# A change to a kernel

A Trainium2 kernel in Tile. Each change is traced through the code before it is run; then its result is given, and at the end why.

## The inputs

From the reference program:

~~~python
D_MODEL = 1024
BATCH = 1
SEQ = 1024
DEPTH = 2
DEC_BATCH = 8
DEC_SEQ = 1
PAST_LEN = 8192
PAGE_SIZE = 128
N_EVEN = (DEPTH + 1) // 2
N_ODD = DEPTH // 2
HGRN_WIDTH = D_MODEL // 2
HGRN_EXPAND = 128
HGRN_HEADS = HGRN_WIDTH // HGRN_EXPAND
HGRN_DK = HGRN_EXPAND
HGRN_DV = HGRN_WIDTH // HGRN_HEADS
HGRN_CHUNK = 64
CONF_WIDTH = D_MODEL - HGRN_WIDTH
CONF_KERNEL = 31
SC_WIDTH = D_MODEL
SC_KERNEL = 3
D_FF = 256 * math.ceil(8 * D_MODEL / 3 / 256)
EVEN_IN = 4 * HGRN_WIDTH + 2 * CONF_WIDTH
ALPHA = (2 * DEPTH) ** 0.25
BETA = (8 * DEPTH) ** -0.25
LN_EPS = 1e-5
RMS_EPS = 1e-6
kernel_name = "hgrn2_conformer_shortconv_hybrid_step"
_drawn_inputs = setup_inputs
def setup_inputs(seed: int = 0) -> dict:
    key = jax.random.key(seed)
    ks = jax.random.split(key, 32)
    nrm = lambda k, shp, s: jax.random.normal(k, shp, jnp.float32) * s
    d = D_MODEL
    even_col_scale = jnp.concatenate([
        jnp.ones((2 * HGRN_WIDTH,)), jnp.full((HGRN_WIDTH,), BETA), jnp.ones((HGRN_WIDTH,)),
        jnp.full((CONF_WIDTH,), BETA), jnp.ones((CONF_WIDTH,))]).astype(jnp.float32)
    sc_col_scale = jnp.concatenate([jnp.ones((2 * SC_WIDTH,)), jnp.full((SC_WIDTH,), BETA)]).astype(jnp.float32)
    return {
        "x_prompt": nrm(ks[0], (BATCH, SEQ, d), 1.0),
        "x_sample": nrm(ks[1], (DEC_BATCH, DEC_SEQ, d), 1.0),
        "state_hgrn": nrm(ks[2], (N_EVEN, DEC_BATCH, HGRN_HEADS, HGRN_DK, HGRN_DV), 0.3),
        "state_conf": nrm(ks[3], (N_EVEN, DEC_BATCH, CONF_KERNEL - 1, CONF_WIDTH), 0.5),
        "state_sconv": nrm(ks[4], (N_ODD, DEC_BATCH, SC_KERNEL - 1, SC_WIDTH), 0.5),
        "w_in_even": nrm(ks[5], (N_EVEN, d, EVEN_IN), d ** -0.5) * even_col_scale,
        "w_out_even": nrm(ks[6], (N_EVEN, HGRN_WIDTH + CONF_WIDTH, d), (HGRN_WIDTH + CONF_WIDTH) ** -0.5 * BETA),
        "hgrn_lb_logits": nrm(ks[7], (N_EVEN, HGRN_WIDTH), 0.1),
        "hgrn_gnorm_w": 1.0 + nrm(ks[8], (N_EVEN, HGRN_DV), 0.05),
        "conf_dw_w": nrm(ks[9], (N_EVEN, CONF_KERNEL, CONF_WIDTH), CONF_KERNEL ** -0.5),
        "conf_dw_b": nrm(ks[10], (N_EVEN, CONF_WIDTH), 0.02),
        "conf_ln_w": 1.0 + nrm(ks[11], (N_EVEN, CONF_WIDTH), 0.05),
        "conf_ln_b": nrm(ks[12], (N_EVEN, CONF_WIDTH), 0.02),
        "sc_w_in": nrm(ks[13], (N_ODD, d, 3 * SC_WIDTH), d ** -0.5) * sc_col_scale,
        "sc_conv_w": nrm(ks[14], (N_ODD, SC_KERNEL, SC_WIDTH), SC_KERNEL ** -0.5),
        "sc_w_out": nrm(ks[15], (N_ODD, SC_WIDTH, d), SC_WIDTH ** -0.5 * BETA),
        "ffn_w1": nrm(ks[16], (DEPTH, d, D_FF), d ** -0.5),
        "ffn_w3": nrm(ks[17], (DEPTH, d, D_FF), d ** -0.5 * BETA),
        "ffn_w2": nrm(ks[18], (DEPTH, D_FF, d), D_FF ** -0.5 * BETA),
        "ln_mix_w": 1.0 + nrm(ks[19], (DEPTH, d), 0.05),
        "ln_mix_b": nrm(ks[20], (DEPTH, d), 0.02),
        "ln_ffn_w": 1.0 + nrm(ks[21], (DEPTH, d), 0.05),
        "ln_ffn_b": nrm(ks[22], (DEPTH, d), 0.02),
    }
def setup_inputs(seed=0):
    import zlib
    import numpy as np
    out = dict(_drawn_inputs(seed))
    spreads = {}
    factors = {'hgrn_gnorm_w': 4.875, 'conf_dw_b': 3.933, 'conf_ln_w': 4.021, 'conf_ln_b': 8.0}
    for name, (base, spread) in spreads.items():
        noise = np.random.default_rng([zlib.crc32(name.encode()), seed]).standard_normal(out[name].shape)
        drawn = base * np.exp(spread * noise) if base else spread * noise
        out[name] = __import__('jax').numpy.asarray(drawn.astype(out[name].dtype))
    for name, factor in factors.items():
        out[name] = (out[name] * factor).astype(out[name].dtype)
    return out
~~~

## The kernel

This version passes the check below.

~~~python
from contextlib import ExitStack
import numpy as np
import concourse.bass as bass
import concourse.tile as tile
from concourse import mybir
from concourse._compat import with_exitstack
F32 = mybir.dt.float32
F32R = mybir.dt.float32r
U8 = mybir.dt.uint8
AF = mybir.ActivationFunctionType
ALU = mybir.AluOpType
PSUM = bass.MemoryType.PSUM
P = 128
D = 1024
SEQ = 1024
NS = 8
T = SEQ + NS
CH = ((0, 384), (384, 768), (768, 1032))
NK = D // P
DFF = 2816
NF = DFF // P
ALPHA = 4.0 ** 0.25
LN_EPS = 1e-5
RMS_EPS = 1e-6
DK = 128
KW = 31
O_BUFS = 8
W_BUFS = 3
SM_BUFS = 3
H_BUFS = 16
SL_BUFS = 6
R_BUFS = 4
WARM = 16
NFIRST = 3
M1 = 2
HD_BUFS = 12
HB_BUFS = 18
HC_BUFS = 24
TP_BUFS = 4
LATER = 1500
DVE_AFFINE = (0,)
DVE_AFFINE_LAST = (5, 6, 7)
SCRIPT = ("S00 C00 X1 C20 S10 C10 S20 G20 C30 S30 X2 C0b S0b G00 G30 G10 L0 Y0 S1b C1b P0 N0 S2b U U U "
          "U C2b S3b D C3b U U U U G01 D G21 G3b G11 L1 G02 G12 G22 R1 L2 Y1 P1 Y2 R2 N1 P2 N2")
NEARLY = 4 * SCRIPT.count("D")
LEVELS = (1, 2, 4, 8, 16, 32, 64)
V_LNMW, V_LNMB, V_LNFW, V_LNFB = 0, 16, 32, 48
V_DWB, V_CLW, V_CLB, V_GN, V_LB, V_SC, V_DW = 64, 68, 72, 76, 77, 81, 105
NV = V_DW + KW * 4
@with_exitstack
def trunk(ctx: ExitStack, tc: tile.TileContext, xT, win0, wout0, win1, wout1, w1, w3, w2, vecs, sh, scf, ssc,
          masks, eye, yT, hp, cp_o, sp_o, hs, cs_o, ss_o):
    nc = tc.nc
    VE, SC, GP, PE = nc.vector, nc.scalar, nc.gpsimd, nc.tensor
    const = ctx.enter_context(tc.tile_pool(name="const", bufs=1))
    big = ctx.enter_context(tc.tile_pool(name="big", bufs=1))
    lnp = ctx.enter_context(tc.tile_pool(name="lnp", bufs=2))
    wsp = ctx.enter_context(tc.tile_pool(name="wsp", bufs=W_BUFS))
    mmp = ctx.enter_context(tc.tile_pool(name="mmp", bufs=8 - SM_BUFS, space=PSUM))
    smp = ctx.enter_context(tc.tile_pool(name="smp", bufs=SM_BUFS, space=PSUM))
    r0, r2 = (big.tile([P, NK, CH[c][1] - CH[c][0]], F32, name=f"r{c}") for c in (0, 2))
    rc = [r0, None, r2]
    ut = r2.rearrange("p k t -> p (k t)")
    hid = []
    X = [[big.tile([P, 4, 384], F32R, name=f"x{c}{n}") for n in ("ha", "hb", "la", "lb")] for c in (0, 1)]
    x2h = big.tile([P, NK, CH[2][1] - CH[2][0]], F32R, name="x2h")
    x2l = big.tile([P, NK, CH[2][1] - CH[2][0]], F32R, name="x2l")
    def xp(k, c):
        if c == 2:
            return x2h[:, k, :], x2l[:, k, :]
        return X[c][k // 4][:, k % 4, :], X[c][2 + k // 4][:, k % 4, :]
    def load_r(c):
        a, b = CH[c]
        if c == 1:
            rc[1] = big.tile([P, NK, 384], F32, name="r1")
        nc.sync.dma_start(rc[c], xT[:, NK * a:NK * b].rearrange("p (k t) -> p k t", k=NK))
    def load_x(c, n):
        a, b = CH[c]
        src = xT[:, NK * a:NK * b].rearrange("p (k t) -> p k t", k=NK)
        for k in range(0, NK, n):
            if c == 0:
                raw = rc[0][:, k:k + n]
            else:
                raw = wsp.tile([P, NK * P], F32, name="raw", bufs=R_BUFS)
                raw = raw[:, :n * (b - a)].rearrange("p (k t) -> p k t", k=n)
            nc.sync.dma_start(raw, src[:, k:k + n, :])
            for j in range(n):
                split(*xp(k + j, c), raw[:, j])
            yield
    def split(hi, lo, src):
        SC.copy(hi, src)
        VE.tensor_tensor(lo, src, hi.bitcast(F32), ALU.subtract)
    wpools = [wsp]
    def unit_tiles():
        pool = wpools.pop(0)
        wpools.append(pool)
        raw = pool.tile([P, NK * P], F32, name="raw", bufs=R_BUFS if pool is wsp else W_BUFS)
        return raw.rearrange("p (k f) -> p k f", f=P), *(pool.tile([P, NK, P], F32R, name=n, bufs=W_BUFS) for n in ("wh", "wl"))
    def load_unit(src, kt, n=NK):
        raw, wh, wl = unit_tiles()
        src = src.rearrange("p (k f) -> p k f", f=P)
        for k in range(0, kt, n):
            e = min(k + n, kt)
            nc.sync.dma_start(raw[:, k:e], src[:, k:e])
            split(wh[:, k:e], wl[:, k:e], raw[:, k:e])
        return wh, wl, kt
    def mm(unit, c, parts=None):
        wh, wl, kt = unit
        ps = mmp.tile([P, 512], F32, name="mm")[:, :CH[c][1] - CH[c][0]]
        for k in range(kt):
            h, l = (parts or xp)(k, c)
            PE.matmul(ps, wl[:, k, :], h, start=k == 0, stop=False)
            PE.matmul(ps, wh[:, k, :], l, start=False, stop=False)
            PE.matmul(ps, wh[:, k, :], h, start=False, stop=k == kt - 1)
        return ps
    on1k = const.tile([P, P], F32, name="on1k")
    VE.memset(on1k, 1.0 / D)
    warm = smp.tile([P, 512], F32, name="sm")
    for _ in range(WARM):
        PE.matmul(warm[:, :P], on1k, on1k, start=True, stop=True)
    first_x = load_x(0, 2)
    next(first_x)
    first_unit = [load_unit(win0[4], NK, 4)]
    for _ in first_x:
        pass
    vec = const.tile([P, NV], F32, name="vec")
    nc.gpsimd.dma_start(vec, vecs)
    ident = const.tile([P, P], F32, name="ident")
    nc.gpsimd.dma_start(ident, eye)
    layer0 = ctx.enter_context(ExitStack())
    own = layer0.enter_context(tc.tile_pool(name="own", bufs=1))
    mk = own.tile([P, 7, 192], U8, name="mk")
    mkd = own.tile([P, 384], U8, name="mkd")
    mraw = big.tile([P, 8, 64], F32, name="mraw", tag="r1")
    nc.gpsimd.dma_start(mraw, masks)
    on512 = own.tile([P, P], F32, name="on512")
    VE.memset(on512, 1.0 / 512)
    ones = const.tile([P, 1], F32, name="ones")
    VE.memset(ones, 1.0)
    mhalf = const.tile([P, 8], F32, name="mhalf")
    VE.memset(mhalf, -0.5)
    GP.tensor_copy(mk.rearrange("p l (c i) -> p l c i", i=64),
                   mraw[:, 0:7, :].unsqueeze(2).broadcast_to([P, 7, 3, 64]))
    GP.tensor_copy(mkd.rearrange("p (c i) -> p c i", i=P), ident.unsqueeze(1).broadcast_to([P, 3, P]))
    lbl = vec[:, V_LB:V_LB + 4]
    lb = const.tile([P, 4], F32, name="lb")
    oml = const.tile([P, 4], F32, name="oml")
    lbt = const.tile([P, 4], F32, name="lbt")
    VE.tensor_tensor(lb, lbl, lbl, ALU.subtract)
    SC.activation(lbt, lb, AF.Exp)
    VE.reciprocal(lb, lbt)
    VE.tensor_tensor(lbt, lb, lbt, ALU.mult)
    VE.tensor_tensor(lb, lbt, lbt, ALU.subtract)
    VE.tensor_scalar(oml, lb, -1.0, 1.0, ALU.mult, ALU.add)
    def col(i):
        return vec[:, i:i + 1]
    def rsqrt_small(dst, src, scale, eps, n, p=P):
        VE.tensor_scalar(dst, src, scale, eps, ALU.mult, ALU.add)
        GP.tensor_tensor(dst, dst, mhalf[:p, :n], ALU.pow)
    steps = []
    def tick():
        if steps and next(steps[0], steps) is steps:
            steps.pop(0)
    def finish():
        while steps:
            tick()
    def begin(g):
        steps.append(g)
        if len(steps) == 1:
            tick()
    def normalise(pairs, w, onesm, denom, last=False):
        acc = lnp.tile([P, 2, 384], F32, name="acc")
        mu = smp.tile([P, 512], F32, name="sm")[:, :w]
        n = len(pairs) - last
        VE.tensor_tensor(acc[:, :, :w], pairs[0], pairs[1], ALU.add)
        for v2 in pairs[2:n]:
            VE.tensor_tensor(acc[:, :, :w], acc[:, :, :w], v2, ALU.add)
        VE.tensor_tensor(acc[:, 0, :w], acc[:, 0, :w], acc[:, 1, :w], ALU.add)
        PE.matmul(mu, onesm, acc[:, 0, :w], start=True, stop=not last)
        if last:
            VE.tensor_tensor(acc[:, 1, :w], pairs[-1][:, 0], pairs[-1][:, 1], ALU.add)
            PE.matmul(mu, onesm, acc[:, 1, :w], start=False, stop=True)
        yield
        nb = 4 if w == 384 else 3
        bw = w // nb
        st = smp.tile([P, 512], F32, name="sm")
        rs = lnp.tile([P, 4], F32, name="rs")
        acc2 = lnp.tile([P, 2, 384], F32, name="acc")
        for j, v2 in enumerate(pairs):
            VE.tensor_tensor(v2, v2, mu.unsqueeze(1).broadcast_to([P, 2, w]), ALU.subtract)
            if j == 0:
                sq = acc2
            elif last and j == 2:
                sq = lnp.tile([P, 2, 384], F32, name="acc")
            else:
                sq = lnp.tile([P, 2, 384], F32, name="sq", bufs=1)
            SC.square(sq[:, :, :w], v2)
            if j and not last:
                VE.tensor_tensor(acc2[:, :, :w], acc2[:, :, :w], sq[:, :, :w], ALU.add)
            if last or j == len(pairs) - 1:
                z = sq if last else acc2
                VE.tensor_tensor(z[:, 0, :w], z[:, 0, :w], z[:, 1, :w], ALU.add)
                for i in range(nb):
                    k = 4 * i + j if last else i
                    PE.matmul(st[:bw, k:k + 1], z[:, 0, i * bw:(i + 1) * bw], ones, start=True, stop=True)
        var = st[:bw, :nb]
        if last:
            var = rs[:bw, :nb]
            VE.tensor_reduce(var, st[:bw, :4 * nb].rearrange("p (i j) -> p i j", j=4), mybir.AxisListType.X, ALU.add)
        rsqrt_small(rs[:bw, :nb], var, 1.0 / denom, LN_EPS, nb, bw)
        yield
        pb = smp.tile([P, 512], F32, name="sm")[:, :w]
        for i in range(nb):
            PE.matmul(pb[:, i * bw:(i + 1) * bw], rs[:bw, i:i + 1].broadcast_to([bw, P]), ident[:bw, :bw],
                      start=True, stop=True)
        for j, v2 in enumerate(pairs):
            VE.tensor_tensor(v2, v2, pb.unsqueeze(1).broadcast_to([P, 2, w]), ALU.mult)
            if j % 2:
                yield
    def layer_norm(c, wi, bi, out=None):
        a, b = CH[c]
        view = rc[c]
        last = out is not None and c == 2
        yield from normalise([view[:, j:j + 2, :] for j in range(0, NK, 2)], b - a, on1k, D, last)
        for k in range(NK):
            v = view[:, k, :]
            if k in (DVE_AFFINE_LAST if last else DVE_AFFINE):
                VE.tensor_scalar(v, v, col(wi + k), col(bi + k), ALU.mult, ALU.add)
            else:
                SC.activation(v, v, AF.Identity, bias=col(bi + k), scale=col(wi + k))
            if out is None:
                split(*xp(k, c), v)
            elif k % 2:
                nc.sync.dma_start(out[:, NK * a:NK * b].rearrange("p (k t) -> p k t", k=NK)[:, k - 1:k + 1, :],
                                  view[:, k - 1:k + 1, :])
            if k % 2:
                yield
    def residual(m, c, ps, first):
        v = rc[c][:, m, :]
        if first:
            VE.scalar_tensor_tensor(v, v, ALPHA, ps, ALU.mult, ALU.add)
        else:
            VE.tensor_tensor(v, v, ps, ALU.add)
    def out_proj(wsrc, chunks):
        for m in range(NK):
            u = load_unit(wsrc[m], NK)
            for c in chunks:
                residual(m, c, mm(u, c), True)
            tick()
    def ffn_up(tile_of, l, m, chunks, put, table=True):
        sl = {}
        u = load_unit(w1[l, m], NK)
        for c in chunks:
            s = tile_of(CH[c][1] - CH[c][0])
            ps = mm(u, c)
            if table:
                SC.activation(s, ps, AF.Silu)
            else:
                SC.activation(s, ps, AF.Sigmoid)
                VE.tensor_tensor(s, ps, s, ALU.mult)
            sl[c] = s
        tick()
        u = load_unit(w3[l, m], NK)
        for c in chunks:
            s = sl[c]
            VE.tensor_tensor(s, mm(u, c), s, ALU.mult)
            split(*put(m, c), s)
        tick()
    def ffn_down(l, ms, chunks, get, first):
        n = len(ms)
        for m in range(NK):
            u = load_unit(w2[l, m][:, ms[0] * P:(ms[0] + n) * P], n)
            for c in chunks:
                ps = mm(u, c, lambda k, c: get(ms[k], c))
                residual(m, c, ps, c in first)
    with tc.tile_pool(name="hg", bufs=1) as hg, tc.tile_pool(name="hg2", bufs=2) as hg2:
        S_end = hg.tile([P, 4, P], F32, name="S_end")
        sc_bufs = [hg.tile([P, 384], F32, name=f"sc{i}") for i in range(2)]
        for t in sc_bufs:
            VE.memset(t, 0.0)
        uhist = hg.tile([P, 4, 30], F32, name="uhist")
        ctile = {}
        uts_used = {1: [], 2: []}
        otile = {}
        def hgrn(h, g, f, q, k, v):
            nch = 2 if g == 2 else 3
            W = nch * P
            sc_buf = sc_bufs[h % 2]
            fp, qp, kp = f[:, :W], q[:, :W], k[:, :W]
            ps = smp.tile([P, 512], F32, name="sm")
            for c in range(nch):
                s = slice(c * P, (c + 1) * P)
                PE.matmul(ps[:, s], kp[:, s], qp[:, s], start=True, stop=True)
            VE.copy_predicated(sc_buf[:, :W], mkd[:, :W], ps[:, :W])
            VE.tensor_tensor(qp, qp, fp, ALU.mult)
            tots = hg.tile([P, 384], F32, name="tots")
            tot, off = fp, 0
            for li, hh in enumerate(LEVELS):
                nb = W // (2 * hh)
                ps = smp.tile([P, 512], F32, name="sm")
                sr = P - hh if hh >= 8 else P
                for c in range(nch):
                    qr = qp[:, c * P:(c + 1) * P].rearrange("p (b two i) -> p b two i", two=2, i=hh)[:, :, 1, :]
                    PE.matmul(ps[:sr, c * 64:(c + 1) * 64].rearrange("p (b i) -> p b i", i=hh),
                              kp[:, c * P:c * P + sr], qr, start=True, stop=True)
                if hh == 64:
                    SC.copy(sc_buf[0:64, :W].rearrange("p (c t) -> p c t", c=nch)[:, :, 64:P],
                            ps[0:64, :W // 2].rearrange("p (c t) -> p c t", c=nch))
                else:
                    dst = sc_buf[:sr, :W].rearrange("p (b two i) -> p b two i", two=2, i=hh)[:, :, 1, :]
                    VE.copy_predicated(dst, mk[:sr, li, :W // 2].rearrange("p (b i) -> p b i", i=hh),
                                       ps[:sr, :W // 2].rearrange("p (b i) -> p b i", i=hh))
                t2 = tot.rearrange("p (b two) -> p b two", two=2)
                q4 = qp.rearrange("p (b two i) -> p b two i", two=2, i=hh)[:, :, 1, :]
                k4 = kp.rearrange("p (b two i) -> p b two i", two=2, i=hh)[:, :, 0, :]
                VE.tensor_tensor(q4, q4, t2[:, :, 0:1].broadcast_to([P, nb, hh]), ALU.mult)
                VE.tensor_tensor(k4, k4, t2[:, :, 1:2].broadcast_to([P, nb, hh]), ALU.mult)
                ntot = tots[:, off:off + nb]
                VE.tensor_tensor(ntot, t2[:, :, 0], t2[:, :, 1], ALU.mult)
                tot, off = ntot, off + nb
            Vt = hg.tile([P, 3, P], F32, name="Vt", bufs=2)
            Kt = hg.tile([P, 3, P], F32, name="Kt", bufs=2)
            for src, dst in ((v, Vt), (kp, Kt)):
                ps = smp.tile([P, 512], F32, name="sm")
                for c in range(nch):
                    PE.transpose(ps[:, c * P:(c + 1) * P], src[:, c * P:(c + 1) * P], ident)
                SC.copy(dst[:, :nch, :], ps[:, :W].rearrange("p (c k) -> p c k", k=P))
            Ss = hg.tile([P, 3, P], F32, name="Ss", bufs=2)
            ps = smp.tile([P, 512], F32, name="sm")
            for c in range(nch):
                PE.matmul(ps[:, c * P:(c + 1) * P], Kt[:, c, :], Vt[:, c, :], start=True, stop=True)
            S_prev = S_end[:, h, :]
            prev = None if g == 0 else S_prev
            for c in range(nch):
                u = ps[:, c * P:(c + 1) * P]
                dst = Ss[:, c, :]
                if prev is None:
                    SC.copy(dst, u)
                else:
                    VE.scalar_tensor_tensor(dst, prev, tot[:, c:c + 1], u, ALU.mult, ALU.add)
                prev = dst
            o = hg.tile([P, 384], F32, name="o", bufs=O_BUFS)
            rs = hg2.tile([P, 6], F32, name="hrs")
            po = smp.tile([P, 512], F32, name="sm")
            for c in range(nch):
                s = slice(c * P, (c + 1) * P)
                S0 = Ss[:, c - 1, :] if c else (None if g == 0 else S_prev)
                PE.matmul(po[:, s], sc_buf[:, s], Vt[:, c, :], start=True, stop=S0 is None)
                if S0 is not None:
                    PE.matmul(po[:, s], qp[:, s], S0, start=False, stop=True)
                osq = hg2.tile([P, P], F32, name="osq")
                SC.activation(osq, po[:, s], AF.Square, accum_out=rs[:, c:c + 1])
            SC.copy(o[:, :W], po[:, :W])
            rsqrt_small(rs[:, :nch], rs[:, :nch], 1.0 / P, RMS_EPS, nch)
            for c in range(nch):
                s = slice(c * P, (c + 1) * P)
                SC.activation(o[:, s], o[:, s], AF.Copy, scale=rs[:, c:c + 1])
            SC.copy(S_prev, Ss[:, nch - 1, :])
            if g == 2:
                nc.sync.dma_start(hp[h], S_prev)
                fs, qs, ks, vs = (z[:, W:W + NS] for z in (f, q, k, v))
                ps = smp.tile([P, 512], F32, name="sm")
                PE.transpose(ps[:NS, 0:P], vs, ident)
                PE.transpose(ps[:NS, P:2 * P], ks, ident)
                kv = hg.tile([NS, 2, P], F32, name="kv")
                SC.copy(kv, ps[:NS, 0:2 * P].rearrange("p (a k) -> p a k", k=P))
                po = smp.tile([P, 512], F32, name="sm")
                osm = o[:, W:W + NS]
                for b0 in range(0, NS, 4):
                    bs = slice(b0, b0 + 4)
                    vm = hg.tile([NS, 4, P], F32, name="vm")
                    S0t = hg.tile([P, 4, P], F32, name="S0t")
                    nc.sync.dma_start(S0t, sh[h][:, bs])
                    VE.tensor_tensor(vm, kv[:, 0:1, :].broadcast_to([NS, 4, P]),
                                     ident[:NS, bs].unsqueeze(2).broadcast_to([NS, 4, P]), ALU.mult)
                    for b in range(4):
                        SC.activation(S0t[:, b], S0t[:, b], AF.Copy, scale=fs[:, b0 + b:b0 + b + 1])
                    ps = smp.tile([P, 512], F32, name="sm")
                    pv = ps.rearrange("p (b v) -> p b v", v=P)
                    PE.matmul(pv, kv[:, 1, :], vm, start=True, stop=True)
                    VE.tensor_tensor(S0t, S0t, pv, ALU.add)
                    nc.sync.dma_start(hs[h][:, bs], S0t)
                    for b in range(4):
                        PE.matmul(po[:, b0 + b:b0 + b + 1], S0t[:, b, :], qs[:, b0 + b:b0 + b + 1], start=True, stop=True)
                SC.copy(osm, po[:, :NS])
                ssq = hg.tile([P, NS], F32, name="ssq")
                SC.square(ssq, po[:, :NS])
                st = smp.tile([P, 512], F32, name="sm")
                PE.matmul(st[:NS, 8:9], ssq, ones, start=True, stop=True)
                rsqrt_small(rs[:NS, 5:6], st[:NS, 8:9], 1.0 / P, RMS_EPS, 1, NS)
                PE.matmul(st[:, 16:16 + NS], rs[:NS, 5:6].broadcast_to([NS, P]), ident[:NS, :NS], start=True, stop=True)
                VE.tensor_tensor(osm, osm, st[:, 16:16 + NS], ALU.mult)
            otile[h, g] = o
        def head_units(h, gs):
            tiles = {g: [hg2.tile([P, 384], F32, name=n) for n in ("f", "q", "k", "v")] for g in gs}
            u = first_unit.pop() if first_unit else load_unit(win0[4 + h], NK)
            for g in gs:
                w = CH[g][1] - CH[g][0]
                f, k = tiles[g][0][:, :w], tiles[g][2][:, :w]
                ps = mm(u, g)
                SC.activation(f, ps, AF.Sigmoid)
                SC.activation(k, ps, AF.Sigmoid, scale=-1.0)
                SC.activation(f, f, AF.Identity, bias=lb[:, h:h + 1], scale=oml[:, h:h + 1])
                SC.activation(k, k, AF.Copy, scale=oml[:, h:h + 1])
            u = load_unit(win0[h], NK)
            for g in gs:
                q = tiles[g][1][:, :CH[g][1] - CH[g][0]]
                ps = mm(u, g)
                SC.activation(q, ps, AF.Sigmoid)
                VE.scalar_tensor_tensor(q, ps, DK ** -0.5, q, ALU.mult, ALU.mult)
            u = load_unit(win0[8 + h], NK)
            for g in gs:
                SC.copy(tiles[g][3][:, :CH[g][1] - CH[g][0]], mm(u, g))
            return tiles
        def put_y(k, c, y):
            split(*xp(k, c), y)
        def gate_units(h, gs):
            u = load_unit(win0[12 + h], NK)
            for g in gs:
                w = CH[g][1] - CH[g][0]
                ps = mm(u, g)
                gt = hg2.tile([P, 384], F32, name="ct")[:, :w]
                SC.activation(gt, ps, AF.Sigmoid)
                VE.scalar_tensor_tensor(gt, ps, col(V_GN), gt, ALU.mult, ALU.mult)
                o = otile[h, g]
                W = 256 if g == 2 else 384
                pt = smp.tile([P, 512], F32, name="sm")
                for c in range(0, W, P):
                    PE.transpose(pt[:, c:c + P], o[:, c:c + P], ident)
                VE.tensor_tensor(o[:, :W], pt[:, :W], gt[:, :W], ALU.mult)
                if g == 2:
                    VE.tensor_tensor(o[:, W:w], o[:, W:w], gt[:, W:w], ALU.mult)
        def conv(i, gs, u, acc):
            w = sum(CH[g][1] - CH[g][0] for g in gs)
            W = w - NS if 2 in gs else w
            VE.tensor_scalar(acc[:, :w], u[:, 30:30 + w], col(V_DW + 30 * 4 + i), col(V_DWB + i), ALU.mult, ALU.add)
            for d in range(1, KW):
                lo = d if gs[0] == 0 else 0
                VE.scalar_tensor_tensor(acc[:, lo:W], u[:, 30 + lo - d:30 + W - d], col(V_DW + (30 - d) * 4 + i),
                                        acc[:, lo:W], ALU.mult, ALU.add)
            if 2 in gs:
                st = hg.tile([P, NS, 30], F32, name="stc", tag="vm")
                nc.sync.dma_start(st, scf[i])
                nw = hg.tile([P, NS, 30], F32, name="ncs", tag="S0t")
                SC.copy(nw[:, :, 0:29], st[:, :, 1:30])
                SC.copy(nw[:, :, 29], u[:, 30 + W:30 + W + NS])
                nc.sync.dma_start(cs_o[i], nw)
                nc.sync.dma_start(cp_o[i], u[:, W:W + 30])
                dw = vec[:, V_DW:V_DW + 120].rearrange("p (j i) -> p i j", i=4)[:, i, :]
                VE.tensor_tensor(st, st, dw.unsqueeze(1).broadcast_to([P, NS, 30]), ALU.mult)
                ts = hg.tile([P, NS], F32, name="tcs")
                VE.tensor_reduce(ts, st, mybir.AxisListType.X, ALU.add)
                VE.tensor_tensor(acc[:, W:W + NS], acc[:, W:W + NS], ts, ALU.add)
        def conv_units(i, gs):
            off, w = {}, 0
            for g in gs:
                off[g] = 30 + w
                w += CH[g][1] - CH[g][0]
            if (gs, i // 2) not in ctile:
                t = hg.tile([P, 2, w], F32, name=f"cc{len(gs)}", bufs=2)
                ctile[gs, i // 2] = t
                for g in gs:
                    ctile[g, i // 2] = t[:, :, off[g] - 30:off[g] - 30 + CH[g][1] - CH[g][0]]
            n = 2112 // (30 + w)
            j = (30 + w) * (len(uts_used[len(gs)]) % n)
            uts_used[len(gs)].append(j)
            u_t = ut[:, j:j + 30 + w]
            parts = {g: u_t[:, off[g]:off[g] + CH[g][1] - CH[g][0]] for g in gs}
            u = load_unit(win0[20 + i], NK)
            for g in gs:
                SC.activation(parts[g], mm(u, g), AF.Sigmoid)
            u = load_unit(win0[16 + i], NK)
            for g in gs:
                VE.tensor_tensor(parts[g], mm(u, g), parts[g], ALU.mult)
            if gs[0]:
                SC.copy(u_t[:, 0:30], uhist[:, i, :])
            else:
                SC.copy(uhist[:, i, :], u_t[:, 384:414])
            p = tc.cur_priority
            tc.cur_priority = p + LATER
            conv(i, gs, u_t, ctile[gs, i // 2][:, i % 2, :])
            tc.cur_priority = p
        def conv_finish(g):
            w = CH[g][1] - CH[g][0]
            pairs = [ctile[g, j] for j in range(2)]
            yield from normalise(pairs, w, on512, 512)
            for i in range(4):
                v = pairs[i // 2][:, i % 2, :]
                sg = hg2.tile([P, 384], F32, name="ct")[:, :w]
                SC.activation(sg, v, AF.Sigmoid, bias=col(V_CLB + i), scale=col(V_CLW + i))
                SC.activation(v, v, AF.Identity, bias=col(V_CLB + i), scale=col(V_CLW + i))
                VE.tensor_tensor(v, v, sg, ALU.mult)
                put_y(4 + i, g, v)
                if i % 2:
                    yield
        def part(m, c):
            j = m % 4
            if not hid:
                hid.append(big.tile([P, 8, 384], F32R, name="hid", tag="r1"))
            return hid[0][:, j, :], hid[0][:, 4 + j, :]
        def rest_of_x(c):
            for _ in load_x(c, 2):
                pass
        def ct_tile(w):
            return hg2.tile([P, 384], F32, name="ct")[:, :w]
        early = 0
        for token in SCRIPT.split():
            op, gs = token[0], {"b": (1, 2)}.get(token[-1]) or (int("0" + token[1:][-1:]),)
            g, i = gs[0], int("0" + token[1:-1])
            if op == "S":
                tiles = head_units(i, gs)
                for g in gs:
                    hgrn(i, g, *tiles[g])
            elif op == "C":
                conv_units(i, gs)
            elif op == "G":
                gate_units(i, gs)
            elif op == "L":
                for _ in conv_finish(g):
                    pass
            elif op == "Y":
                for h in range(4):
                    put_y(h, g, otile[h, g][:, :CH[g][1] - CH[g][0]])
            elif op == "X":
                rest_of_x(g)
            elif op == "R":
                load_r(g)
            elif op == "P":
                out_proj(wout0, gs)
            elif op == "N":
                for _ in layer_norm(g, V_LNMW, V_LNMB):
                    pass
            elif op == "U":
                ffn_up(ct_tile, 0, early, (0,), part, False)
                early += 1
            elif op == "D":
                ffn_down(0, list(range(early - 4, early)), (0,), part, (0,) if early == 4 else ())
    layer0.close()
    ALL = (0, 1, 2)
    (X0HA, X0HB, X0LA, X0LB), (X1HA, X1HB, X1LA, X1LB) = X
    def project(pair, T, uv, out, done):
        raws = []
        for w in (*pair, None, None):
            r = wsp.tile([P, NK * P], F32, name="raw", bufs=R_BUFS).rearrange("p (k f) -> p k f", f=P)
            if w is not None:
                nc.sync.dma_start(r, w.rearrange("p (k f) -> p k f", f=P))
            raws.append(r)
        a, b, sa, sb = raws
        lo, hi = slice(0, 4), slice(4, 8)
        def parts(r, n=NK):
            wh = wsp.tile([P, NK, P], F32R, name="wh")
            wl = wsp.tile([P, NK, P], F32R, name="wl")
            split(wh[:, :n], wl[:, :n], r)
            return [(wh[:, s], wl[:, s]) for s in (lo, hi)]
        def product(w, t):
            ps = mmp.tile([P, 512], F32, name="mm")[:, :384]
            for k in range(4):
                PE.matmul(ps, w[1][:, k], t[0][:, k], start=k == 0, stop=False)
                PE.matmul(ps, w[0][:, k], t[1][:, k], start=False, stop=False)
                PE.matmul(ps, w[0][:, k], t[0][:, k], start=False, stop=k == 3)
            return ps
        def put(i, c, x, y, op):
            o = out(i, c)
            VE.tensor_tensor(o, x, y, op)
            done(i, c, o)
        A11, A12 = parts(a)
        u, v = uv
        p1 = product(A11, (X0HA, X0LA))
        SC.copy(u, p1)
        p2 = product(A12, (X0HB, X0LB))
        put(0, 0, u, p2, ALU.add)
        VE.tensor_tensor(sa[:, hi], a[:, lo], b[:, lo], ALU.add)
        VE.tensor_tensor(sa[:, lo], sa[:, hi], b[:, hi], ALU.add)
        S2, S3 = parts(sa)
        p6 = product(S2, T[2])
        VE.tensor_tensor(u, u, p6, ALU.add)
        p7 = product(S3, T[3])
        VE.tensor_tensor(v, p7, u, ALU.subtract)
        VE.tensor_tensor(sb[:, lo], sa[:, lo], a[:, hi], ALU.add)
        VE.tensor_tensor(sb[:, hi], b[:, lo], b[:, hi], ALU.add)
        S4, S1 = parts(sb)
        p3 = product(S4, (X1HB, X1LB))
        VE.tensor_tensor(u, u, p3, ALU.add)
        p5 = product(S1, (X1HA, X1LA))
        put(1, 1, v, p5, ALU.subtract)
        put(0, 1, u, p5, ALU.add)
        A22, _ = parts(b[:, hi], 4)
        p4 = product(A22, T[4])
        put(1, 0, v, p4, ALU.add)
    def add(tile, hi, lo):
        VE.tensor_tensor(tile, hi.bitcast(F32), lo.bitcast(F32), ALU.add)
    def t2_t3(T):
        for k in (slice(0, 2), slice(2, 4)):
            a, b = (lnp.tile([P, 2, 384], F32, name="acc") for _ in "ab")
            c = lnp.tile([P, 2, 384], F32, name="sq", bufs=1)
            add(a, X1HA[:, k], X1LA[:, k])
            add(b, X1HB[:, k], X1LB[:, k])
            VE.tensor_tensor(c, a, b, ALU.subtract)
            split(T[3][0][:, k], T[3][1][:, k], c)
            c = lnp.tile([P, 2, 384], F32, name="sq", bufs=1)
            add(c, X0HA[:, k], X0LA[:, k])
            VE.tensor_tensor(c, c, a, ALU.subtract)
            VE.scalar_tensor_tensor(b, c, -1.0, b, ALU.mult, ALU.subtract)
            split(T[2][0][:, k], T[2][1][:, k], b)
    def t1_t4(T):
        for k in (slice(0, 2), slice(2, 4)):
            a, b = (lnp.tile([P, 2, 384], F32, name="acc") for _ in "ab")
            c = lnp.tile([P, 2, 384], F32, name="sq", bufs=1)
            add(a, X1HA[:, k], X1LA[:, k])
            add(b, X0HA[:, k], X0LA[:, k])
            VE.tensor_tensor(a, b, a, ALU.subtract)
            split(X1HA[:, k], X1LA[:, k], a)
            add(b, X1HB[:, k], X1LB[:, k])
            VE.scalar_tensor_tensor(b, a, -1.0, b, ALU.mult, ALU.subtract)
            add(c, X0HB[:, k], X0LB[:, k])
            VE.tensor_tensor(c, c, b, ALU.add)
            split(T[4][0][:, k], T[4][1][:, k], c)
    class Swiglu:
        def __init__(self, l):
            self.l, self.parts = l, {}
        def up(self, ms, chunks):
            for m in ms:
                ffn_up(self.tmp, self.l, m, chunks, self.put)
        def norm(self, c, out=None):
            begin(layer_norm(c, V_LNFW + 8 * self.l, V_LNFB + 8 * self.l, out))
        def down(self, ms, chunks, first=()):
            n = len(ms)
            q = NK // n
            for m0 in range(0, NK, q):
                raw, wh, wl = unit_tiles()
                src = w2[self.l, m0:m0 + q][:, :, ms[0] * P:(ms[0] + n) * P].rearrange("q p f -> p q f")
                nc.sync.dma_start(raw.rearrange("p (q n) f -> p q (n f)", q=q), src)
                split(wh, wl, raw)
                for j in range(q):
                    u = wh[:, j * n:(j + 1) * n], wl[:, j * n:(j + 1) * n], n
                    for c in chunks:
                        residual(m0 + j, c, mm(u, c, lambda k, c: self.parts[ms[k], c]), c in first)
                tick()
        def head_pool(self, act):
            def put(m, c):
                t = act.tile([P, 2, 384], F32R, name="hd", bufs=HD_BUFS)[:, :, :CH[c][1] - CH[c][0]]
                self.parts[m, c] = t[:, 0], t[:, 1]
                return self.parts[m, c]
            self.put = put
            self.tmp = lambda w: act.tile([P, 386], F32, name="sl", bufs=SL_BUFS)[:, :w]
        def main_pool(self, act):
            def put(m, c):
                self.parts[m, c] = [act.tile([P, 384], F32R, name="hb", bufs=HB_BUFS)[:, :CH[c][1] - CH[c][0]]
                                    for _ in "hl"]
                return self.parts[m, c]
            self.put = put
            self.tmp = lambda w: act.tile([P, 384], F32, name="hb", bufs=HB_BUFS)[:, :w]
            self.short = lambda: act.tile([P, 384], F32, name="tp", bufs=TP_BUFS)
        def up_g(self, m):
            s = {(i, c): self.tmp(384) for i in (0, 1) for c in (0, 1)}
            def step(w, out, done):
                project((w[self.l, m], w[self.l, m + 1]), self.T, (self.short(), self.short()), out, done)
            step(w1, lambda i, c: s[i, c], lambda i, c, p: SC.activation(s[i, c], p, AF.Silu))
            yield
            def gate(i, c, p):
                VE.tensor_tensor(s[i, c], p, s[i, c], ALU.mult)
                split(*self.put(m + i, c), s[i, c])
            step(w3, lambda i, c: self.short(), gate)
            yield
        def main_g(self, first):
            before = None
            for m in range(first, NF, 2):
                steps = self.up_g(m)
                next(steps)
                if before is not None:
                    self.down((before, before + 1), (0, 1))
                next(steps)
                before = m
            self.down((before, before + 1), (0, 1))
        def tail(self, act, first, out):
            def put(m, c):
                self.parts[m, c] = [act.tile([P, 264], F32R, name="hb", bufs=HC_BUFS) for _ in "hl"]
                return self.parts[m, c]
            self.put = put
            self.tmp = lambda w: act.tile([P, 264], F32, name="hb", bufs=HC_BUFS)
            wpools.append(act)
            for m in range(first, NF, 4):
                ms = list(range(m, min(m + 4, NF)))
                self.up(ms, (2,))
                self.down(ms, (2,))
                if m == first:
                    self.norm(0, out)
                    self.norm(1, out)
            wpools.remove(act)
            finish()
            self.norm(2, out)
            if out is not None:
                finish()
    def t_pair(pool, j):
        return [pool.tile([P, 4, 384], F32R, name=f"t{j}{n}") for n in "hl"]
    F0 = Swiglu(0)
    with tc.tile_pool(name="t0", bufs=1, reuse_waits="tile") as tp:
        F0.T = {j: t_pair(tp, j) for j in (2, 3)}
        with tc.tile_pool(name="head0", bufs=1, reuse_waits="tile") as act:
            F0.head_pool(act)
            ms = list(range(NEARLY, NEARLY + 4))
            for c in ALL:
                F0.up(ms[:NFIRST], (c,))
            F0.up(ms[NFIRST:], ALL)
            F0.down(ms, ALL, (1, 2))
            for m in range(0, NEARLY, 4):
                ms = list(range(m, m + 4))
                F0.up(ms, (1, 2))
                if m == 0:
                    t2_t3(F0.T)
                p = tc.cur_priority
                F0.down(ms, (1, 2))
        with tc.tile_pool(name="main0", bufs=1, reuse_waits="tile") as act:
            F0.T[4] = t_pair(act, 4)
            F0.main_pool(act)
            q = tc.cur_priority
            tc.cur_priority = p
            t1_t4(F0.T)
            tc.cur_priority = q
            F0.main_g(NEARLY + 4)
    with tc.tile_pool(name="tail0", bufs=1, reuse_waits="tile") as act:
        F0.tail(act, NEARLY + 4, None)
    with tc.tile_pool(name="mix", bufs=1, reuse_waits="tile") as act:
        T = {j: t_pair(act, j) for j in (2, 3, 4)}
        stt = act.tile([P, NK, 2, NS], F32, name="stt")
        nc.sync.dma_start(stt, ssc)
        nws = act.tile([P, NK, 2, NS], F32, name="nws")
        SC.copy(nws[:, :, 0, :], stt[:, :, 1, :])
        nwp = act.tile([P, NK, 2], F32, name="nwp")
        zhist = act.tile([P, NK, 2], F32, name="zhist")
        zs = {(i, c): act.tile([P, 2 + CH[c][1] - CH[c][0]], F32, name=f"z{i}{c}") for c in ALL for i in range(NK)}
        def ends(i, c):
            z = zs[i, c]
            if c:
                SC.copy(z[:, 0:2], zhist[:, i, :])
            if c < 2:
                SC.copy(zhist[:, i, :], z[:, 384:386])
        def taps(i, c, y):
            w0, w1_, w2_ = (col(V_SC + 8 * j + i) for j in range(3))
            z = zs[i, c]
            w = CH[c][1] - CH[c][0]
            e = w - NS if c == 2 else w
            VE.tensor_scalar(y, z[:, 2:2 + w], w2_, None, ALU.mult)
            for d, wd in ((1, w1_), (2, w0)):
                lo = d if c == 0 else 0
                VE.scalar_tensor_tensor(y[:, lo:e], z[:, 2 + lo - d:2 + e - d], wd, y[:, lo:e], ALU.mult, ALU.add)
            if c == 2:
                s = y[:, e:w]
                VE.scalar_tensor_tensor(s, stt[:, i, 1, :], w1_, s, ALU.mult, ALU.add)
                VE.scalar_tensor_tensor(s, stt[:, i, 0, :], w0, s, ALU.mult, ALU.add)
                SC.copy(nws[:, i, 1, :], z[:, 2 + e:2 + w])
                SC.copy(nwp[:, i, :], z[:, e:2 + e])
        def two(name, bufs):
            t = lnp.tile([P, 2, 384], F32, name=name, bufs=bufs)
            return t[:, 0], t[:, 1]
        def mix1(i, chunks):
            u = load_unit(win1[8 + i], NK)
            for c in chunks:
                SC.copy(zs[i, c][:, 2:], mm(u, c))
            tick()
            u = load_unit(win1[16 + i], NK)
            ys = {}
            for c in chunks:
                z = zs[i, c]
                VE.tensor_tensor(z[:, 2:], mm(u, c), z[:, 2:], ALU.mult)
                ends(i, c)
                ys[c] = two("acc", 2)[0][:, :CH[c][1] - CH[c][0]]
                taps(i, c, ys[c])
            tick()
            u = load_unit(win1[i], NK)
            for c in chunks:
                VE.tensor_tensor(zs[i, c][:, 2:], mm(u, c), ys[c], ALU.mult)
            tick()
        def mix_g(i):
            def z(m, c):
                return zs[i + m, c][:, 2:]
            project((win1[8 + i], win1[9 + i]), T, two("acc", 2), z, lambda m, c, p: None)
            def gate(m, c, p):
                VE.tensor_tensor(z(m, c), p, z(m, c), ALU.mult)
            project((win1[16 + i], win1[17 + i]), T, two("acc", 2), lambda m, c: two("sq", 1)[0], gate)
            for m in (0, 1):
                for c in (0, 1):
                    ends(i + m, c)
            def last(m, c, p):
                taps(i + m, c, last.y)
                VE.tensor_tensor(z(m, c), p, last.y, ALU.mult)
            def out(m, c):
                o, last.y = two("sq", 1)
                return o
            project((win1[i], win1[1 + i]), T, two("acc", 2), out, last)
        def parts_of(c):
            for k in range(NK):
                split(*xp(k, c), zs[k, c][:, 2:])
        mix1(0, (0, 1))
        t2_t3(T)
        mix1(1, (0, 1))
        finish()
        t1_t4(T)
        for i in range(0, NK, 2):
            if i:
                mix_g(i)
            for j in (i, i + 1):
                mix1(j, (2,))
            if i == NK - 2:
                for c in ALL:
                    parts_of(c)
        nc.sync.dma_start(ss_o, nws)
        nc.sync.dma_start(sp_o, nwp)
    F1 = Swiglu(1)
    with tc.tile_pool(name="t1", bufs=1, reuse_waits="tile") as tp:
        F1.T = {j: t_pair(tp, j) for j in (2, 3)}
        with tc.tile_pool(name="head1", bufs=1, reuse_waits="tile") as act:
            F1.head_pool(act)
            ms = list(range(4))
            for c in ALL:
                out_proj(wout1, (c,))
                finish()
                begin(layer_norm(c, V_LNMW + 8, V_LNMB + 8))
                if c:
                    F1.up(ms[:NFIRST], (c - 1,))
            finish()
            F1.up(ms[:NFIRST], (2,))
            F1.up(ms[NFIRST:], ALL)
            t2_t3(F1.T)
            p = tc.cur_priority
            F1.down(ms, ALL, ALL)
        with tc.tile_pool(name="main1", bufs=1, reuse_waits="tile") as act:
            F1.T[4] = t_pair(act, 4)
            F1.main_pool(act)
            q = tc.cur_priority
            tc.cur_priority = p
            t1_t4(F1.T)
            tc.cur_priority = q
            F1.main_g(4)
    with tc.tile_pool(name="tail1", bufs=1, reuse_waits="tile") as act:
        F1.tail(act, 4, yT)
def _masks():
    m = np.zeros((P, 8, 64), np.float32)
    s = np.arange(P)
    for li, h in enumerate(LEVELS):
        t = np.arange(P).reshape(-1, 2, h)[:, 1, :].reshape(-1)
        ok = (s[:, None] // (2 * h) == t[None, :] // (2 * h)) & (s[:, None] % (2 * h) < h)
        m[:, li, :] = ok
    return m
def _units(w):
    K, N = w.shape
    return np.ascontiguousarray(w.reshape(K // P, P, N // P, P).transpose(2, 1, 0, 3)).reshape(N // P, P, K)
def _cols(v):
    return v.reshape(-1, P).T
def kernel(**inputs):
    import concourse.bacc as bacc
    from concourse.bass_utils import run_bass_kernel_spmd
    I = {k: np.asarray(v) for k, v in inputs.items()}
    x = np.concatenate([I["x_prompt"][0], I["x_sample"][:, 0]], axis=0)
    vecs = np.concatenate([_cols(I[n]) for n in (
        "ln_mix_w", "ln_mix_b", "ln_ffn_w", "ln_ffn_b", "conf_dw_b", "conf_ln_w", "conf_ln_b", "hgrn_gnorm_w",
        "hgrn_lb_logits", "sc_conv_w", "conf_dw_w")], axis=1)
    arrays = {
        "xT": np.concatenate([x[a:b].T.reshape(NK, P, b - a).transpose(1, 0, 2).reshape(P, -1) for a, b in CH], axis=1),
        "win0": _units(I["w_in_even"][0]), "wout0": _units(I["w_out_even"][0]),
        "win1": _units(I["sc_w_in"][0]), "wout1": _units(I["sc_w_out"][0]),
        "w1": np.stack([_units(w) for w in I["ffn_w1"]]), "w3": np.stack([_units(w) for w in I["ffn_w3"]]),
        "w2": np.stack([_units(w) for w in I["ffn_w2"]]),
        "vecs": vecs,
        "sh": I["state_hgrn"][0].transpose(1, 2, 0, 3),
        "scf": I["state_conf"][0].reshape(NS, 30, 4, P).transpose(2, 3, 0, 1),
        "ssc": I["state_sconv"][0].reshape(NS, 2, NK, P).transpose(3, 2, 1, 0),
        "masks": _masks(), "eye": np.eye(P, dtype=np.float32),
    }
    outs = {"yT": (P, NK * T), "hp": (4, P, P), "cp": (4, P, 30), "sp": (P, NK, 2), "hs": (4, P, NS, P),
            "cs": (4, P, NS, 30), "ss": (P, NK, 2, NS)}
    nc = bacc.Bacc("TRN2", target_bir_lowering=False, num_devices=1, dynamic_dma_scratch_size=4096)
    feeds, args = {}, []
    for n, a in arrays.items():
        a = np.ascontiguousarray(a)
        feeds["in_" + n] = a
        args.append(nc.dram_tensor("in_" + n, a.shape, mybir.dt.from_np(a.dtype), kind="ExternalInput").ap())
    for n, s in outs.items():
        args.append(nc.dram_tensor("out_" + n, s, F32, kind="ExternalOutput").ap())
    with tile.TileContext(nc) as tc:
        trunk(tc, *args)
    res = run_bass_kernel_spmd(nc, [feeds], core_ids=[0]).results[0]
    g = {n: np.asarray(res["out_" + n]) for n in outs}
    y = np.concatenate([g["yT"][:, NK * a:NK * b].reshape(P, NK, b - a).transpose(1, 0, 2).reshape(D, b - a)
                        for a, b in CH], axis=1)
    return (
        np.ascontiguousarray(y[:, :SEQ].T)[None],
        np.ascontiguousarray(y[:, SEQ:].T)[:, None],
        g["hp"][None, None],
        np.ascontiguousarray(g["cp"].reshape(512, 30).T)[None, None],
        np.ascontiguousarray(g["sp"].transpose(2, 1, 0).reshape(2, D))[None, None],
        np.ascontiguousarray(g["hs"].transpose(2, 0, 1, 3))[None],
        np.ascontiguousarray(g["cs"].transpose(2, 3, 0, 1).reshape(NS, 30, 512))[None],
        np.ascontiguousarray(g["ss"].transpose(3, 2, 1, 0).reshape(NS, 2, D))[None],
    )
~~~

## The check

Each version is built for the chip and then run in the instruction-level simulator with its race detector on. The run must end, and the outputs must be finite and agree with the reference within bounds. A version can fail by a data race, a semaphore race, a deadlock, NaN or inf, wrong values, a read of memory that it has not written, or a refusal by the build. The simulator fills memory that was never written with NaN and refuses most reads of bytes that still belong to an earlier tile. Tile gives a tile its slot at its first write; tiles of one tag take their slots in the order in which the code first writes them, while other ready work may be reordered; a deadlock over slots is found when the kernel is built. The race detector takes semaphore waits and drains, with what follows from them, as order. Queue order serves between TensorE's matmuls and transposes, except in the row-tile case below; on another engine it does not order a compute instruction's write after an earlier compute instruction's read, whatever the distance. It also counts as data races, when nothing orders them, two engines on one PSUM bank and 32-partition quadrant, reads included; two matmuls from different row tiles of one tiling mode into one bank and quadrant; and two Pool instructions in which different Q7 cores both read or both write the same 16 partitions, the cores being counted from each operand's start partition. A wait on an engine's compute instruction covers its earlier compute instructions. Most reads of SBUF or PSUM bytes last written under another tensor's name are refused, padding included.

## Change 1, to the kernel above

~~~diff
--- before.py
+++ after.py
@@ -764,7 +764,10 @@
                 z = zs[i, c]
                 VE.tensor_tensor(z[:, 2:], mm(u, c), z[:, 2:], ALU.mult)
                 ends(i, c)
-                ys[c] = two("acc", 2)[0][:, :CH[c][1] - CH[c][0]]
+                if c == 2:
+                    ys[c] = act.tile([P, 264], F32, name="y2")
+                else:
+                    ys[c] = two("acc", 2)[0]
                 taps(i, c, ys[c])
             tick()
             u = load_unit(win1[i], NK)
@@ -791,19 +794,37 @@
         def parts_of(c):
             for k in range(NK):
                 split(*xp(k, c), zs[k, c][:, 2:])
+        def t_steps():
+            for k in (0, 2):
+                (B11, B21), (B12, B22) = ((rc[c][:, k:k + 2], rc[c][:, 4 + k:6 + k]) for c in (0, 1))
+                ks = slice(k, k + 2)
+                a, b = (lnp.tile([P, 2, 384], F32, name="acc") for _ in "ab")
+                VE.tensor_tensor(a, B12, B22, ALU.subtract)
+                split(T[3][0][:, ks], T[3][1][:, ks], a)
+                yield
+                VE.tensor_tensor(b, B11, B12, ALU.subtract)
+                split(X1HA[:, ks], X1LA[:, ks], b)
+                yield
+                a = lnp.tile([P, 2, 384], F32, name="sq", bufs=1)
+                VE.scalar_tensor_tensor(a, b, -1.0, B22, ALU.mult, ALU.subtract)
+                split(T[2][0][:, ks], T[2][1][:, ks], a)
+                yield
+                b = lnp.tile([P, 2, 384], F32, name="acc")
+                VE.tensor_tensor(b, B21, a, ALU.add)
+                split(T[4][0][:, ks], T[4][1][:, ks], b)
+                yield
         mix1(0, (0, 1))
-        t2_t3(T)
         mix1(1, (0, 1))
         finish()
-        t1_t4(T)
-        for i in range(0, NK, 2):
-            if i:
-                mix_g(i)
-            for j in (i, i + 1):
-                mix1(j, (2,))
-            if i == NK - 2:
-                for c in ALL:
-                    parts_of(c)
+        begin(t_steps())
+        for i in range(NK):
+            mix1(i, (2,))
+        finish()
+        parts_of(2)
+        for i in range(2, NK, 2):
+            mix_g(i)
+        parts_of(0)
+        parts_of(1)
         nc.sync.dma_start(ss_o, nws)
         nc.sync.dma_start(sp_o, nwp)
     F1 = Swiglu(1)
@@ -812,14 +833,14 @@
         with tc.tile_pool(name="head1", bufs=1, reuse_waits="tile") as act:
             F1.head_pool(act)
             ms = list(range(4))
-            for c in ALL:
+            for c in (2, 0, 1):
                 out_proj(wout1, (c,))
                 finish()
                 begin(layer_norm(c, V_LNMW + 8, V_LNMB + 8))
-                if c:
-                    F1.up(ms[:NFIRST], (c - 1,))
+            F1.up(ms[:NFIRST], (2,))
+            F1.up(ms[:NFIRST], (0,))
             finish()
-            F1.up(ms[:NFIRST], (2,))
+            F1.up(ms[:NFIRST], (1,))
             F1.up(ms[NFIRST:], ALL)
             t2_t3(F1.T)
             p = tc.cur_priority
~~~

### Trace

1. Hunks in order.
   - `mix1`: for c == 2, the tap output moves from `lnp` tag `acc` to a new `act` tile `y2`, [P, 264] F32. For c in (0, 1) it stays on `acc` at full width 384.
   - After `parts_of`: a new generator `t_steps` builds T3, T1 (into X1HA/X1LA), T2 and T4 from `rc[0]`/`rc[1]`, using `acc` (2 slots) and `sq` (1 slot).
   - Driver: `t2_t3(T)` and `t1_t4(T)` go. `mix1(i, (2,))` now runs for all i from 0 to 7, then `parts_of(2)`, then `mix_g(2, 4, 6)`, then `parts_of(0)` and `parts_of(1)`.
   - head1: chunk order becomes (2, 0, 1), and the `up` calls follow all three projections.

2. Space for `y2`, in bytes per partition, padded to 32.
   - const: 512 + 928 + 512 + 32 + 32 + 96 = 2112.
   - big: r0 12288, r2 8448, X 8 × 6144 = 49152, x2h and x2l 16896, r1 12288, total 99072.
   - lnp: 6144 + 64 + 3072 = 9280.
   - wsp: 16384 + 24576 = 40960.
   - These sum to 151424.
   - mix: T 36864, stt and nws 1024, nwp and zhist 128, zs 8 × (1568 + 1568 + 1088) = 33792, total 71808.
   - The old peak is 223232, and with 1056 more it is 224288. The limit from 224 KiB active minus the 4096 scratch is about 225280. It fits with less than 1,000 left.

3. `t_steps` algebra, with B11 and B21 as the halves of `rc[0]`, and B12 and B22 as the halves of `rc[1]`.
   - T3 = B12 − B22, as in `t2_t3`.
   - The new X1HA holds B11 − B12, the same as the `b - a` in `t1_t4`.
   - T2 = −(B11 − B12) − B22, as before.
   - T4 = B21 + T2, as before.
   - `rc[0]` and `rc[1]` hold the affine results that `layer_norm` split into X, and nothing writes them again until `residual` in head1. The source bytes are valid and all source operands are SBUF F32.

4. Could X1HA be overwritten while still needed as plain x? Its plain readers are `mix1(0, (0, 1))` and `mix1(1, (0, 1))`, both written before `begin(t_steps())`. Later `mix1(i, (2,))` calls use `x2h`/`x2l` only. In `project`, `product(S1, (X1HA, X1LA))` wants T1. The write-after-read edge is tracked by Tile, so this closes.

5. Slots of `acc` during `t_steps`. `begin` finds an empty list after `finish()` and ticks once. The 8 yields use three ticks per `mix1`, so the generator ends during the third call. The first writes run a, b, then the second b per k, each after the last reader of the slot's old tile has been emitted. `mix1` with (2,) takes no `acc` tile now, so nothing interleaves on that tag. `sq` is rewritten for k = 2 only after the VE add into T4 has read it. No cycle appears.

6. `y2` has one slot. `taps` writes all 264 columns through `VE.tensor_scalar(y, z[:, 2:2 + w], ...)`, and `VE.tensor_tensor(zs[i, c][:, 2:], mm(u, c), ys[c], ALU.mult)` reads them before the next `mix1` writes a new one. Written before read, and released in order.

7. The reordered driver moves `mix1(i, (2,))` ahead of `mix_g(i)`. Does chunk 2 need anything that `mix_g` produces? `mix1` calls `ends(i, 2)`, which runs `if c: SC.copy(z[:, 0:2], zhist[:, i, :])`. The only writer of that slice is `if c < 2: SC.copy(zhist[:, i, :], z[:, 384:386])`, in `ends(i, 0)` and `ends(i, 1)`.
   - i = 0 and 1: `mix1(0, (0, 1))` and `mix1(1, (0, 1))` ran before the loop, so rows 0 and 1 of `zhist` hold the end of chunk 1.
   - i = 2: `mix1(2, (2,))` copies `zhist[:, 2, :]`. Its writer, the loop `ends(i + m, c)` in `mix_g(2)`, comes after all eight `mix1` calls and `parts_of(2)`.
   - i = 7: its writer is in `mix_g(6)`, the last call, so the same happens.
   
   In the old order `mix_g(i)` ran first in every trip with i ≥ 2, and the preloop calls served i = 0 and 1.

8. Could another line fill `zhist` rows 2 to 7? No memset touches it. The whole tile gets its slot at the write of row 0, and rows 2 to 7 are untouched then. Dependency tracking cannot help, since the writer is later in the program: it becomes a write after the read.

9. What do those bytes hold? `zhist` lies about 37.9 KB into the mix region. That region was previously the tail0, main0 and head0 pools, and tail0 alone spans 25344 + 36864 = 62208 bytes there. The bytes most likely carry another tile's data, otherwise the NaN fill. Either way the copy reads bytes no `zhist` write made. If it were let through, `taps` would use `z[:, 1]` and `z[:, 0]` for the first two columns of chunk 2.

10. Remaining places.
    - `parts_of(2)` writes x2h/x2l after all eight chunk-2 units.
    - `parts_of(0)` and `parts_of(1)` follow the last `mix_g`, which is the last reader of X0 and T1.
    - head1: `out_proj((2,))` reads x2, and `layer_norm(2)` rewrites it only afterwards, with `finish()` between norms.
    - `F1.up((2,))` follows norm 2's `finish()`. `F1.up((0,))` follows norm 0's. `up((1,))` follows the last `finish()`.
    - `hd` takes 9 + 3 = 12 tiles against `HD_BUFS = 12`.
    - None of these faults.

11. Weighing: the space is tight but adds up, and the T algebra, `acc` slots and head1 order hold. The `zhist[:, 2, :]` read at `mix1(2, (2,))` precedes its only writer on every schedule. The forecast is a refused read of memory not written under that tile; NaN in the outputs is the lesser alternative.

Verdict before the run: it reads memory that it has not written, or goes out of bounds (chance of passing: 3 in 100).

### Result

The version read memory that it had not written, or went out of bounds.

~~~text
RuntimeError: Attempt to read data for sbuf tensor zhist_12299 (id: 1231) accessed memory that's potentially conflicting with
  - wh_12079 (line 98, id: 1202)
~~~

## Trying a fix

Step 7 found it: rows 2 to 7 are copied before `mix_g` writes them. The message's `zhist_12299` is that tile, and `wh_12079` the earlier tile still owning the bytes, likely a tail0 weight as step 9 expects. Each later chunk-2 pair must follow its own `mix_g(i)`.

~~~diff
--- before.py
+++ after.py
@@ -818,10 +818,12 @@
         finish()
         begin(t_steps())
-        for i in range(NK):
+        for i in (0, 1):
             mix1(i, (2,))
         finish()
-        parts_of(2)
         for i in range(2, NK, 2):
             mix_g(i)
+            for j in (i, i + 1):
+                mix1(j, (2,))
+        parts_of(2)
         parts_of(0)
         parts_of(1)
~~~

Rows 0 and 1 come from the preloop calls; every later row is written by `mix_g` before its chunk-2 copy. Two `mix1` calls give six ticks after the one in `begin`, and `finish()` completes `t_steps` before T is read. No tile is added, and `y2` keeps chunk 2 off `acc`. `parts_of(2)` still follows every reader of x2. The remaining risk is a fault hidden in the new head1 order, which looks sound. Chance of passing: 90 in 100.

The patched version passed the check.

The run confirms in the simulator that the patch cures the fault; the patched version was not run on a chip. "Each later chunk-2 pair must follow" asks too much: only the copy in `ends` needs the row, and the units `win1[8 + i]` and `win1[16 + i]` read no history. The patch gives up the whole hoist of the chunk-2 pairs for blocks 2 to 7 and returns them to the old interleaving. "every reader of x2" holds for `mix1`; `out_proj` reads x2 later. The tail0 owner follows from the code: beside `wsp`, which stays open and keeps its own bytes, a `wh` tile is placed only in a pool added by `wpools.append(act)` in `tail`, and tail1 comes later.

## Why change 1 failed

The deciding rule is the order in the code, enforced by the check's refusal of another tile's bytes: Tile orders a read after a write only when the write comes earlier in the program. Before the change, `mix_g(i)` preceded both `mix1(j, (2,))` calls of its trip.

On a chip `taps` would use old weight data in the first two columns of chunk 2, in channel blocks 2 to 7: wrong values (not run).

The trace in hindsight. The forecast was right. Step 7 decided it, and it holds.

Step 9 left open whether the bytes were another tile's or NaN fill; the message settles it as a `wh` tile. Recounted, `zhist` starts at 36864 + 512 + 512 + 64 = 37952 in mix. If the tags are laid out in order of use, tail0's `wh` slots begin at 25344 + 12288 = 37632, which agrees; that layout is a guess.

The run reached the simulator, so step 2's space sum of 224288 against 225280 was not refused. The patched version keeps `y2`, `t_steps` and the (2, 0, 1) order and passes, which supports steps 3 to 6 and 10 in the simulator. Step 5's tick count is that of change 1, and the passing run does not test it.

To carry over. When a loop over one chunk is hoisted ahead of the loop over the others, check every carried history tile row by row: which call writes the value that each read needs, and whether that call still comes before the read.
